# A change to a kernel

A Trainium2 kernel in Tile. Each change is traced through the code before it is run; then its result is given, and at the end why.

## The inputs

From the reference program:

~~~python
D_MODEL = 1024
BATCH = 1
SEQ = 256
DEPTH = 2
DEC_BATCH = 8
DEC_SEQ = 8
PAST_LEN = 2048
PAGE_SIZE = 128
N_MIXERS = 2
N_LAYERS_A = (DEPTH + 1) // 2
N_LAYERS_B = DEPTH // 2
EPS = 1e-6
D_A = 2 * D_MODEL
G_A = 8
DG_A = D_A // G_A
CHUNK_A = 128
H_B = 8
DK_B = D_MODEL // 8
DV_B = 2 * D_MODEL // H_B
D_B = H_B * DV_B
QK_B = 2 * H_B * DK_B
PROJ_B = QK_B + 2 * D_B + 2 * H_B
CONV_B = 4
CHUNK_B = 64
F_BIAS_INIT = 3.0
D_FF = 2816
CONV_F = 3
kernel_name = "hybrid_gmlp_mlstm_convffn_step"
_drawn_inputs = setup_inputs
def setup_inputs(seed: int = 0) -> dict:
    key = jax.random.key(seed)
    ks = jax.random.split(key, 32)
    def nrm(k, shape, scale):
        return jax.random.normal(k, shape, jnp.float32) * scale
    return {
        "x_prompt": nrm(ks[0], (BATCH, SEQ, D_MODEL), 1.0),
        "x_sample": nrm(ks[1], (DEC_BATCH, DEC_SEQ, D_MODEL), 1.0),
        "state_mlstm_C": nrm(ks[2], (N_LAYERS_B, DEC_BATCH, H_B, DK_B, DV_B), 0.1),
        "state_mlstm_n": nrm(ks[3], (N_LAYERS_B, DEC_BATCH, H_B, DK_B), 0.5),
        "state_mlstm_m": nrm(ks[4], (N_LAYERS_B, DEC_BATCH, H_B), 1.0),
        "state_mlstm_conv": nrm(ks[5], (N_LAYERS_B, DEC_BATCH, CONV_B - 1, QK_B), 1.0),
        "state_ffn_conv": nrm(ks[6], (DEPTH, DEC_BATCH, CONV_F - 1, D_FF), 1.0),
        "norm_mix_g": 1.0 + nrm(ks[7], (DEPTH, D_MODEL), 0.02),
        "norm_ffn_g": 1.0 + nrm(ks[8], (DEPTH, D_MODEL), 0.02),
        "final_norm_g": 1.0 + nrm(ks[9], (D_MODEL,), 0.02),
        "a_w_in": nrm(ks[10], (N_LAYERS_A, D_MODEL, 2 * D_A), D_MODEL ** -0.5),
        "a_ln_g": 1.0 + nrm(ks[11], (N_LAYERS_A, D_A), 0.02),
        "a_ln_b": nrm(ks[12], (N_LAYERS_A, D_A), 0.02),
        "a_w_s": nrm(ks[13], (N_LAYERS_A, G_A, CHUNK_A, CHUNK_A), CHUNK_A ** -0.5),
        "a_b_s": 1.0 + nrm(ks[14], (N_LAYERS_A, G_A, CHUNK_A), 0.1),
        "a_w_out": nrm(ks[15], (N_LAYERS_A, D_A, D_MODEL), D_A ** -0.5),
        "b_w_in": nrm(ks[16], (N_LAYERS_B, D_MODEL, PROJ_B), D_MODEL ** -0.5),
        "b_conv_w": nrm(ks[17], (N_LAYERS_B, CONV_B, QK_B), CONV_B ** -0.5),
        "b_conv_b": nrm(ks[18], (N_LAYERS_B, QK_B), 0.02),
        "b_bias_i": nrm(ks[19], (N_LAYERS_B, H_B), 0.1),
        "b_bias_f": F_BIAS_INIT + nrm(ks[20], (N_LAYERS_B, H_B), 0.5),
        "b_gn_g": 1.0 + nrm(ks[21], (N_LAYERS_B, D_B), 0.02),
        "b_w_out": nrm(ks[22], (N_LAYERS_B, D_B, D_MODEL), D_B ** -0.5),
        "f_w_up": nrm(ks[23], (DEPTH, D_MODEL, 2 * D_FF), D_MODEL ** -0.5),
        "f_conv_w": nrm(ks[24], (DEPTH, CONV_F, D_FF), CONV_F ** -0.5),
        "f_conv_b": nrm(ks[25], (DEPTH, D_FF), 0.02),
        "f_w_down": nrm(ks[26], (DEPTH, D_FF, D_MODEL), D_FF ** -0.5),
    }
def setup_inputs(seed=0):
    import zlib
    import numpy as np
    out = dict(_drawn_inputs(seed))
    spreads = {}
    factors = {'final_norm_g': 2.845, 'a_ln_g': 2.909, 'a_ln_b': 2.906, 'b_gn_g': 6.943, 'f_conv_b': 3.72}
    for name, (base, spread) in spreads.items():
        noise = np.random.default_rng([zlib.crc32(name.encode()), seed]).standard_normal(out[name].shape)
        drawn = base * np.exp(spread * noise) if base else spread * noise
        out[name] = __import__('jax').numpy.asarray(drawn.astype(out[name].dtype))
    for name, factor in factors.items():
        out[name] = (out[name] * factor).astype(out[name].dtype)
    return out
~~~

## The kernel

This version passes the check below. Parts that the changes do not touch are left out, as marked.

~~~python
from contextlib import ExitStack, contextmanager
import numpy as np
import concourse.bass as bass
import concourse.bacc as bacc
import concourse.tile as tile
from concourse import mybir
from concourse.bass_utils import run_bass_kernel_spmd
F32 = mybir.dt.float32
F32R = mybir.dt.float32r
AF = mybir.ActivationFunctionType
ALU = mybir.AluOpType
MULT, ADD, SUB, MAX = ALU.mult, ALU.add, ALU.subtract, ALU.max
P = 128
EPS = 1e-6
TP = 256
NB, NS = 8, 8
T = TP + NB * NS
D = 1024
KD = D // P
DA = 2048
KA = DA // P
NH = 8
# ... lines 23 to 25 left out
KF = DFF // P
CW = DV + 2
HV = 160
V_MIX, V_FFN, V_FIN, V_GN, V_LG, V_LB, V_CB, V_FB, V_FW, V_CW = 0, 16, 32, 40, 56, 72, 88, 104, 148, 280
NVEC = V_CW + 64
# ... lines 31 to 34 left out
def weave(t):
    return t.rearrange("p (a b) -> p b a", a=2)
def weave_v(t):
    return t[:, :, :CW // 2].rearrange("p a b -> p b a")
class Net:
    def __init__(self, nc, tc, I, O):
        self.nc, self.tc, self.I, self.O = nc, tc, I, O
# ... lines 42 to 51 left out
    def mm(self, out, lhsT, rhs, start, stop, skip=False):
        self.pin(self.nc.tensor.matmul(out, lhsT, rhs, start=start, stop=stop, skip_group_check=skip))
    def tr(self, out, in_, ident):
        self.pin(self.nc.tensor.transpose(out, in_, ident))
    def mm3(self, out, ah, al, bh, bl, start, stop):
        self.mm(out, ah, bh, start, False)
        self.mm(out, ah, bl, False, False)
        self.mm(out, al, bh, False, stop)
    def weights(self):
        I = self.I
        q = []
        def add(w, b, *groups, k0=0):
            for kn in groups:
                q.append((w, b, k0, kn))
                k0 += kn
        add(I["a_wv"], 0, 4)
        add(I["a_wv"], 4, 4)
        add(I["a_wv"], 0, 4, k0=4)
        for b in range(1, 4):
            add(I["a_wv"], b, 4, 4)
        add(I["a_wv"], 4, 4, k0=4)
        for b in range(5, 16):
            add(I["a_wv"], b, 8)
        for b in range(16):
            add(I["a_win"], b, 8)
        for b in range(KD):
            add(I["a_wo"], b, 8, 8)
        def ffn(l):
            for b in range(2 * KF):
                add(I["f_up"][l], b, 8)
# ... lines 82 to 88 stand in the diff
                if (h, r) == (NH - 1, 4):
                    for k0, n in ((8, 4), (12, 2)):
                        for b in (0, 1):
                            add(I["b_wo"], b, n, k0=k0)
                add(I["b_win"], 6 * h + r, 8)
                for b in self.EARLY_OUT.get((h, r), ()):
                    add(I["b_wo"], b, 8)
        add(I["b_wo"], 2, 6, k0=8)
        add(I["b_wo"], (0, 1, 2), 6, k0=14)
        for b in range(3, KD):
            add(I["b_wo"], b, 8, k0=8)
        ffn(1)
        self.wq = q
        self.loaded, self.halved, self.used = [], [], 0
# ... lines 103 to 105 left out
    def prefetch(self, n, m):
        nc = self.nc
        while len(self.loaded) < min(n, len(self.wq)):
            w, b, k0, kn = self.wq[len(self.loaded)]
            raw = self.wraw.tile([P, 8, P], F32, tag="raw", name="raw")
            if isinstance(b, tuple):
                n = kn // len(b)
                for j, m_ in enumerate(b):
                    self.last_load = nc.sync.dma_start(raw[:, j * n:j * n + n, :], w[m_, :, k0:k0 + n, :])
            else:
                for j, z in ((0, 2), (2, 4)) if len(self.loaded) < 2 else ((0, kn),):
                    self.last_load = self.hold(nc.sync.dma_start(raw[:, j:z, :], w[b, :, k0 + j:k0 + z, :]))
            self.loaded.append(raw)
        while len(self.halved) < min(m, len(self.wq)):
            i = len(self.halved)
            raw, kn = self.loaded[i], self.wq[i][3]
# ... lines 122 to 133 stand in the diff
                    self.hold(nc.vector.tensor_copy(wh[:, a, :], raw[:, a, :]))
                    self.x_parts(0)
                for c in (a, z)[not i:]:
                    self.last_split = self.hold(nc.scalar.copy(wh[:, c, :], raw[:, c, :]))
                for c in (a, z):
                    self.last_low = self.hold(nc.vector.tensor_tensor(wl[:, c, :], raw[:, c, :], wh[:, c, :].bitcast(F32), op=SUB))
                self.halved.append((wh, wl))
                continue
            self.last_split = self.hold(nc.scalar.copy(wh[:, :kn, :], raw[:, :kn, :]))
            self.last_low = nc.vector.tensor_tensor(wl[:, :kn, :], raw[:, :kn, :], wh[:, :kn, :].bitcast(F32), op=SUB)
            self.hold(self.last_low)
            self.halved.append((wh, wl))
    @contextmanager
    def behind_split(self):
        with self.tc.issue_after(self.last_split.ins), self.tc.issue_after(self.last_low.ins):
            yield
    def take(self):
        i = self.used
        self.prefetch(i + 1 + self.AHEAD, i + 1 + self.SPLIT_AHEAD)
        self.used += 1
        wl = self.halved[i]
        self.halved[i] = None
        return wl, self.wq[i][3]
    def chunk(self, ps, rhs, first, last, part=None, mid=None):
        if part is None:
            (wh, wl), kn = self.take()
        else:
# ... lines 161 to 168 stand in the diff
                    self.mm(ps[:, :T], wh[:, k, :], xl, False, False)
                if sweep:
                    self.mm(ps[:, :T], wl[:, k, :], xh, False, last and k == kn - 1)
    def block(self, kt, rhs, ps=None, mid=None):
        if ps is None:
            ps = self.psm.tile([P, 512], F32, tag="pm", name="pm")
        done = 0
        while done < kt:
            kn = self.wq[self.used][3]
            self.chunk(ps, lambda k: rhs(done + k), done == 0, done + kn == kt, mid=mid)
            done += kn
        return ps
    def natural(self, ps, xs, hooks, k):
        while k < KD:
            for f in hooks.get(k, ()):
                f()
            (wh, wl), kn = self.take()
            if self.used <= 2:
                h, l, xx = self.xh[:, 0, :], self.xl[:, 0, :], xs[:, 0, :]
                parts = [[x[:, j:j + 2, :].rearrange("p a b -> p b a") for j in (0, 2)] for x in (wh, wl)]
                for j in (0, 1):
                    for ts, x, w in (((0, 1), h, 0), ((0, 1), l, 0), ((0, 1), h, 1), ((2,), xx, 0), ((2,), xx, 1)):
                        for t in ts:
                            self.mm(ps[t][:, j * TP:(j + 1) * TP], x[:, t * P:(t + 1) * P] if t < 2 else x, parts[w][j],
                                    j == 0 and w == 0 and x is not l, False, skip=True)
                return
            for j in range(0, kn, 4):
                w, u = [x[:, j:j + 4, :].rearrange("p (c a) b -> p c b a", a=2) for x in (wh, wl)]
                h0, h1 = self.xh[:, k, :P], self.xh[:, k, P:TP]
                l0, l1 = self.xl[:, k, :P], self.xl[:, k, P:TP]
                a, z = k == 0, k == KD - 1
                for t, x, y, st, sp in ((0, h0, w, a, False), (1, h1, w, a, False), (0, l0, w, False, False),
                                        (1, l1, w, False, False), (2, xs[:, k, :], w, a, False), (0, h0, u, False, z),
                                        (1, h1, u, False, z), (2, xs[:, k, :], u, False, z)):
                    self.mm(ps[t], x, y, st, sp, skip=True)
                k += 1
    def vec(self, c):
        return self.xv[:, c:c + 1] if c < 16 else self.vecs[:, c:c + 1]
    def norm_block(self, m, gcol):
        nc = self.nc
        x, h, l = self.xT[:, m, :], self.xh[:, m, :], self.xl[:, m, :]
        if gcol != V_MIX:
# ... lines 211 to 213 left out
        self.hold(nc.vector.scalar_tensor_tensor(l, x, g, h.bitcast(F32), op0=MULT, op1=SUB))
    def square_block(self, m, keep=False):
        nc = self.nc
        x = self.xT[:, m, :]
# ... lines 218 to 220 left out
        else:
            self.sq = self.tp.tile([P, T], F32, tag="sq", name="sq", bufs=2)
            self.sq_made = nc.scalar.activation(self.sq, x, AF.Square)
            if not keep:
                self.acc_made = nc.vector.tensor_tensor(self.acc, self.acc, self.sq, op=ADD)
    def tokens(self, a, t):
        return a[:, (0, P, T - P)[t]:(P, TP, T)[t]]
    def norm_cols(self, parts=None, twice=False):
        nc = self.nc
        parts = parts or [self.acc]
        pc = self.psa.tile([P, 512], F32, tag="pa", name="pc")
        pv = pc[:, 0:6].rearrange("p (t e) -> p t e", e=2)
        for t in range(3):
            for i, a in enumerate(parts):
                self.mm(pv[:, t, :], self.tokens(a, t), self.ones[:, :2], i == 0, i == len(parts) - 1)
        rc = self.tp.tile([P, 3], F32, tag="rc", name="rc", bufs=2)
        ms = self.tp.tile([P, 3], F32, tag="ms", name="ms", bufs=2)
        self.mean_made = nc.vector.tensor_scalar(ms, pv[:, :, 0], 1.0 / D, EPS, op0=MULT, op1=ADD)
        if twice:
            self.ms_made = nc.scalar.copy(ms[:64, 2:3], ms[64:, 2:3])
        self.rc_made = nc.gpsimd.tensor_tensor(rc, ms, self.mhalf.to_broadcast([P, 3]), op=ALU.pow)
        self.rc = rc
    def norm_row(self, split=True):
        nc = self.nc
        if not split:
            dg = self.tp.tile([P, T], F32, tag="sq", name="dg", bufs=2)
            pb = self.psa.tile([P, 512], F32, tag="pa", name="pb")
            for t, (c0, cs) in enumerate(((0, slice(0, P)), (P, slice(0, P)), (TP, slice(64, P)))):
                nc.vector.tensor_scalar(dg[:, c0:c0 + cs.stop - cs.start], self.ident[:, cs], self.rc[:, t:t + 1], None, op0=MULT)
            self.mm(pb[:, :T], self.ones, dg, True, True)
            rb = self.tp.tile([P, T], F32, tag="rb", name="rb", bufs=1)
            self.rb_made = nc.scalar.copy(rb, pb[:, :T])
            self.rb = rb
            return
        self.norm_spread(self.norm_diag())
    def norm_diag(self, vector=False):
# ... lines 257 to 263 left out
        nc.vector.tensor_tensor(rcl, self.rc, rcf, op=SUB)
# ... lines 265 to 272 left out
    def norm_spread(self, parts):
        nc = self.nc
        dh, dl = parts
        pb = self.psa.tile([P, 512], F32, tag="pa", name="pb")
        self.mm(pb[:, :T], self.onesr, dh, True, False)
        self.mm(pb[:, :T], self.onesr, dl, False, True)
        rb = self.tp.tile([P, T], F32, tag="rb", name="rb", bufs=1)
        self.rb_made = nc.scalar.copy(rb, pb[:, :T])
        self.rb = rb
    def x_rhs(self, k):
        return self.xh[:, k, :], self.xl[:, k, :]
    def residual(self, m, ps):
        x = self.xT[:, m, :]
        self.nc.vector.tensor_tensor(x, ps[:, :T], x, op=ADD)
# ... lines 287 to 290 left out
    def split_y(self, yh, yl, y):
        self.split(halves(yh), halves(yl), parity(y))
    def split(self, yh, yl, y):
        self.parts = (self.nc.scalar.copy(yh, y), self.nc.vector.tensor_tensor(yl, y, yh.bitcast(F32), op=SUB))
    def layer_a(self):
        nc, tc, I, O = self.nc, self.tc, self.I, self.O
        with tc.tile_pool(name="ya", bufs=1) as yp, tc.tile_pool(name="la", bufs=1) as lp:
# ... lines 298 to 311 left out
            def x_in(k):
                c = slice(16 + k * T, 16 + k * T + T)
                self.hold(nc.sync.dma_start(self.xv[:, c], I["xv"][:, c]))
            def x_parts(k):
                self.norm_block(k, V_MIX)
                nc.gpsimd.tensor_copy(xs[:, k, :64], self.xh[:, k, TP:T])
                nc.gpsimd.tensor_copy(xs[:, k, 64:], self.xl[:, k, TP:T])
# ... lines 319 to 324 left out
            def load_ws():
# ... lines 326 to 328 left out
                for (r, c), (_, z) in (quads, quads[::-1]):
# ... lines 330 to 332 left out
                self.pin(nc.sync.dma_start(bs, I["a_bs"].to_broadcast([P, NH, P])))
                with tc.issue_after(self.rc_made.ins):
                    nc.gpsimd.tensor_tensor(ws, ws, trit.unsqueeze(1).to_broadcast([P, NH, P]), op=MULT)
                    for r, c in quads:
                        nc.gpsimd.tensor_tensor(wss[r, :, c], wss[r, :, c], bdt[r].unsqueeze(1).to_broadcast([64, NH, 64]), op=MULT)
            def row_sums():
                wsh = lp.tile([P, NH, P], F32R, name="wsh")
                wsl = lp.tile([P, NH, P], F32R, name="wsl")
                with self.behind_split():
                    self.split(wsh, wsl, ws)
                for i in range(2):
                    pr = self.psa.tile([P, 512], F32, tag="pa", name="pr")
                    for w, a, z in ((wsh, True, False), (wsl, False, True)):
                        self.mm(pr, self.onesr, w[:, 4 * i:4 * i + 4, :].rearrange("p g t -> p (g t)"), a, z)
                    nc.scalar.copy(rsum[:, 4 * i:4 * i + 4, :].rearrange("p g t -> p (g t)"), pr)
            def group(q, hooks, k=0):
                if q not in vps:
                    pool, tag = (self.psa, "pa") if q % 2 else (self.psm, "pm")
                    vps[q] = [pool.tile([P, 512], F32, tag=tag, name="pv_a") for _ in range(3)]
                self.natural(vps[q], xs, hooks, k)
            def v_out(q):
# ... lines 354 to 357 left out
                for par, r, o in ((0, slice(64, P), slice(0, 64)), (1, slice(0, 64), slice(64, P))):
                    nc.scalar.copy(tmp[r], s4[o, :, par, :])
                    nc.vector.tensor_tensor(tmp[r], s4[r, :, par, :], tmp[r], op=ADD)
# ... lines 361 to 380 left out
            self.pin(nc.sync.dma_start(self.vecs[:, 16:], I["vecs"][:, 16:]))
            group(1, {1: (squares,), 6: (lambda: self.norm_cols(twice=True), lambda: v_out(0))}, 1)
            rows = []
            group(2, {0: (lambda: v_out(1), load_ws), 4: (lambda: rows.append(self.norm_diag()),)})
            group(3, {0: (lambda: self.norm_spread(*rows), lambda: v_out(2))})
# ... lines 386 to 388 left out
            def v_stats():
                for r, o in ((slice(64, P), slice(0, 64)), (slice(0, 64), slice(64, P))):
                    nc.scalar.copy(sts[r, 4:, :], sts[o, :4, :])
                for t in range(3):
                    nc.vector.bn_aggr(mv[:, t, :], st[:, t] if t < 2 else sts)
                nc.vector.tensor_scalar(ve, mv[:, :, 1], EPS, None, op0=ADD)
                nc.gpsimd.tensor_tensor(rs, ve, self.mhalf.to_broadcast([P, 3]), op=ALU.pow)
# ... lines 396 to 401 left out
            def gains_in(q):
# ... lines 403 to 405 left out
                for par, r in enumerate((slice(64, P), slice(0, 64))):
                    self.pin(nc.sync.dma_start(gB[r], I["a_ln_g"][par:par + 1, cs].to_broadcast([64, 512])))
                    self.pin(nc.sync.dma_start(bB[r], I["a_ln_b"][par:par + 1, cs].to_broadcast([64, 512])))
                gains.append((gB, bB))
            def v_rows(q):
# ... lines 411 to 415 left out
                nc.vector.tensor_tensor(bB, bB, gB, op=ADD)
# ... lines 417 to 419 left out
            def mix(b):
                g = b // 2
                pm = self.psa.tile([P, 512], F32, tag="pa", name="pmix")
                for t in range(2):
                    self.mm(pm[:, t * P:(t + 1) * P], v[:, t, b * P:(b + 1) * P], ws[:, g, :], True, True)
                if b % 2 == 0:
                    self.mm(pm[:, TP:TP + P], vs[:, g, :], wss[:, g, :], True, True)
                    ms[g] = pm[:, TP:TP + 64]
                    ms[g, 1] = pm[:, TP + 64:TP + P]
                sm = ms.pop((g, 1)) if b % 2 else ms.pop(g)
                b2 = lp.tile([P, 1, P], F32, tag="b2", name="b2", bufs=2)
                nc.vector.scalar_tensor_tensor(b2, rsum[:, g:g + 1, :], self.vec(V_LB + b), bs[:, g:g + 1, :], op0=MULT, op1=ADD)
                y = self.tp.tile([P, T], F32, tag="yf", name="y_a", bufs=2)
                lg = self.vec(V_LG + b)
                nc.vector.scalar_tensor_tensor(
                    y[:, :TP].rearrange("p (c t) -> p c t", c=2), pm[:, :TP].rearrange("p (c t) -> p c t", c=2), lg,
                    b2.to_broadcast([P, 2, P]), op0=MULT, op1=ADD)
                nc.vector.scalar_tensor_tensor(
                    y[:, TP:].rearrange("p (b t) -> p b t", b=NB), sm.rearrange("p (b t) -> p b t", b=NB), lg,
                    b2[:, :, :NS].to_broadcast([P, NB, NS]), op0=MULT, op1=ADD)
# ... lines 440 to 446 stand in the diff
                if b == 0:
                    row_sums()
                    v_stats()
                t = lp.tile([P, T], F32, tag="ur", name="ur", bufs=2)
                nc.vector.tensor_tensor(halves(t), parity(ps[:, :T]), halves(self.rb), op=MULT)
                u = lp.tile([P, T], F32, tag="u", name="u", bufs=6)
                nc.scalar.activation(u, t, AF.Gelu_apprx_tanh)
                us[b] = u
                if 2 <= b < 2 + len(tables):
                    with tc.issue_after(self.last_load.ins):
                        nc.sync.dma_start(*tables[b - 2])
                if b in (9, 12):
                    gains_in(b // 3 - 3)
# ... lines 460 to 468 left out
            for m in range(KD):
                self.residual_norm(m, self.block(KA, rhs), V_FFN)
                if m in (1, 3):
                    v_rows(m // 2)
    def ffn(self, l, gnext):
        nc, tc, I, O = self.nc, self.tc, self.I, self.O
        NPAD = 2 + TP + 10 * NB
        NC = NPAD - 2
        with tc.tile_pool(name=f"yf{l}", bufs=1) as yp, tc.tile_pool(name=f"lf{l}", bufs=1) as lp:
            yh = yp.tile([P, KF, T], F32R, name=f"yh_f{l}")
            yl = yp.tile([P, KF, T], F32R, name=f"yl_f{l}")
            stt = self.fst[l]
            nst = lp.tile([P, KF, 18], F32, name=f"fns{l}")
            pads = []
            for i in range(3):
                pd = lp.tile([P, NPAD], F32, name=f"fpad{l}_{i}")
                nc.gpsimd.memset(pd[:, 0:2], 0.0)
                pads.append(pd)
            gls = {}
            def conv(b, ps):
# ... lines 489 to 491 left out
                nc.vector.tensor_tensor(pd[:, 2:258], ps[:, :TP], self.rb[:, :TP], op=MULT)
                nc.vector.tensor_tensor(ps_[:, :, 2:10], ps[:, TP:T].rearrange("p (b e) -> p b e", e=8),
                                        self.rb[:, TP:].rearrange("p (b e) -> p b e", e=8), op=MULT)
# ... lines 495 to 499 left out
                for i in (1, 2):
                    nc.vector.scalar_tensor_tensor(cv, pd[:, i:i + NC], self.vec(w + i * KF), cv, op0=MULT, op1=ADD)
                gl = lp.tile([P, T], F32, tag="gl", name="fgl", bufs=4)
                nc.scalar.activation(gl[:, :TP], cv[:, :TP], AF.Gelu_apprx_tanh)
                nc.scalar.activation(gl[:, TP:].rearrange("p (b e) -> p b e", e=8),
                                     cv[:, 256:].rearrange("p (b e) -> p b e", e=10)[:, :, 2:10], AF.Gelu_apprx_tanh)
                gls[b] = gl
            def gate(b, ps):
                gl = gls.pop(b)
                y = self.tp.tile([P, T], F32, tag="yf", name="y_f", bufs=2)
                nc.vector.tensor_tensor(y, ps[:, :T], self.rb, op=MULT)
                nc.vector.tensor_tensor(y, y, gl, op=MULT)
                self.split_y(yh[:, b, :], yl[:, b, :], y)
            for i in range(KF // 2):
                b = 2 * i
                p0 = self.block(KD, self.x_rhs)
                if i == 0:
# ... lines 517 to 523 stand in the diff
                    conv(b, p0)
                    conv(b + 1, self.block(KD, self.x_rhs))
                gate(b, self.block(KD, self.x_rhs) if i else p2)
                gate(b + 1, self.block(KD, self.x_rhs))
            nc.sync.dma_start(O["f_state"][l], nst)
            rhs = lambda k: (yh[:, k, :], yl[:, k, :])
            if gnext is not None:
                for m in range(KD):
                    self.residual_norm(m, self.block(KF, rhs), gnext)
            else:
                self.final(lambda m: self.block(KF, rhs), lp)
    def final(self, block, lp):
        nc, O = self.nc, self.O
        xg = lp.tile([P, KD, T], F32, name="xg")
        def gain(m, c=slice(0, T)):
            return nc.scalar.activation(xg[:, m, c], self.xT[:, m, c], AF.Copy, scale=self.vec(V_FIN + m))
        last = KD - 1
        for m in range(last):
            self.residual(m, block(m))
            self.square_block(m)
            gain(m)
        ps = block(last)
        x = self.xT[:, last, :]
        sq = self.tp.tile([P, T], F32, tag="sq", name="sq", bufs=2)
        pcs = [self.psa.tile([P, 512], F32, tag="pa", name="pc") for _ in range(3)]
# ... lines 549 to 551 left out
        rows = {}
        def turn(t, m0, m1):
            if t not in rows:
                pool, tag = ((self.psm, "pm"), (self.psa, "pa"))[t]
                rows[t] = [pool.tile([P, 512], F32, tag=tag, name="pt") for _ in range(2)]
            for m in range(m0, m1):
                self.tr(rows[t][m // 4][:, m % 4 * P:(m % 4 + 1) * P], xg[:, m, cols[t]], self.ident)
        def power(a, z):
            nc.gpsimd.tensor_tensor(rc[:, a:z], ms[:, a:z], self.mhalf.to_broadcast([P, z - a]), op=ALU.pow)
        for t in range(3):
            self.mm(pcs[t][:, :2], self.tokens(self.acc, t), self.ones[:, :2], True, False)
        for c in cols:
            self.pin(nc.vector.tensor_tensor(x[:, c], ps[:, c], x[:, c], op=ADD))
            self.pin(nc.scalar.activation(sq[:, c], x[:, c], AF.Square))
        self.pin(gain(last, cols[0]))
        self.pin(gain(last, slice(P, T)))
        turn(0, 0, 2)
        for t in range(3):
            self.mm(pcs[t][:, :2], self.tokens(sq, t), self.ones[:, :2], False, True)
            self.pin(nc.vector.tensor_scalar(ms[:, t:t + 1], pcs[t][:, :1], 1.0 / D, EPS, op0=MULT, op1=ADD))
# ... lines 572 to 576 left out
        def out(t, a, z, make):
            b, o = a // 512, a % 512
            self.pin(make(y[:, t, a:z], rows[t][b][:, o:o + z - a], rc[:, t:t + 1]))
# ... lines 580 to 584 left out
        pb = self.psm.tile([P, 512], F32, tag="pm", name="pb")
        self.mm(pb[:, :64], rc[:, 2:3].to_broadcast([P, P]), self.ident[:, 64:], True, True)
        ys = lp.tile([P, KD, 64], F32, name="y_s")
        self.pin(nc.vector.tensor_tensor(ys, xg[:, :, TP:], pb[:, :64].unsqueeze(1).to_broadcast([P, KD, 64]), op=MULT))
        nc.sync.dma_start(O["y"][:, 2 * D:], ys)
    def layer_b(self):
        nc, tc, I, O = self.nc, self.tc, self.I, self.O
        mm, mm3 = self.mm, self.mm3
# ... lines 593 to 595 left out
        with ExitStack() as ctx:
            lp = ctx.enter_context(tc.tile_pool(name="lb", bufs=1))
            stt, mk = self.bst, self.mk
# ... lines 599 to 605 left out
            for i in range(3):
                pd = lp.tile([P, NPAD], F32, name=f"bpad{i}")
                nc.gpsimd.memset(pd[:, 0:3], 0.0)
                pads.append(pd)
# ... lines 610 to 613 left out
            def apart(x):
                return x.rearrange("p (j e) -> p j e", e=32)[:, :, :16]
            def gates(rp):
                bif, rst, selr = self.bif, self.rst, self.selr
                RS = rp.tile([P, 384], F32, name="RS")
                nc.gpsimd.memset(RS, 0.0)
                nc.gpsimd.memset(X.bitcast(F32), 0.0)
                m0 = bif[:8, 1:1 + NB]
                def row(name, n=T):
                    return rp.tile([8, n], F32, name=name)
                b, m, aM, g = [row("g" + str(i)) for i in range(4)]
                zi, az = [rp.tile([40, T], F32, name=n) for n in ("zi", "az")]
                ig, z, az = zi[:8], zi[32:], az[32:]
# ... lines 627 to 642 stand in the diff
                with tc.issue_after(first.ins):
# ... lines 644 to 652 stand in the diff
                with tc.issue_after(ln.ins):
                    nc.scalar.activation(mo[:, 0:1], bif[:8, 0:1], AF.Tanh)
                v_epi(0, 0, p1)
                state_in(0)
                low = qk_epi(0, 1, self.block(KD, self.x_rhs))
                nc.vector.tensor_tensor_scan(b, rst[32:, 0, :], az, 0.0, op0=MULT, op1=SUB)
                nc.vector.tensor_tensor(a, ig, b, op=SUB)
                nc.vector.tensor_copy(aM, a)
                nc.vector.tensor_scalar(aM[:, 0:1], a[:, 0:1], 0.0, None, op0=MAX)
                nc.vector.tensor_tensor(aM[:, TP::NS], a[:, TP::NS], m0, op=MAX)
                nc.vector.tensor_tensor_scan(M, rst[:8, 1, :], aM, -1e30, op0=ADD, op1=MAX)
                nc.vector.tensor_tensor(m, b, M, op=ADD)
                nc.gpsimd.tensor_copy(mo[:, 0:1], m[:, TP - 1:TP])
# ... lines 666 to 668 left out
                nc.vector.tensor_tensor(seg(wi[:, :64]), m0.unsqueeze(2).to_broadcast([8, NB, NS]), seg(M[:, TP:]), op=SUB)
                nc.vector.tensor_tensor(wi[:, 64:72], m0, ML, op=SUB)
                nc.scalar.activation(Xf[:, T:392], wi, AF.Exp)
                nc.sync.dma_start(I["rows"], Xf)
                nc.vector.tensor_copy(X[0:8], Xf)
                nc.vector.tensor_tensor(X[32:40], Xf, X[0:8].bitcast(F32), op=SUB)
                nc.vector.tensor_scalar(gnh, self.vecs[:, V_GN:V_GN + 16], 0.5, None, op0=MULT)
                nc.vector.tensor_scalar(g[:, :TP], a[:, :TP], M[:, TP - 1:TP], None, op0=SUB)
                nc.vector.tensor_tensor(seg(g[:, TP:]), seg(a[:, TP:]), ML.unsqueeze(2).to_broadcast([8, NB, NS]), op=SUB)
# ... lines 678 to 682 left out
                v_epi(0, 1, self.block(KD, self.x_rhs))
                state_in(0)
                o_epi(0, 0, self.block(KD, self.x_rhs))
                with tc.issue_after(low.ins):
                    ps = self.block(KD, self.x_rhs)
                pt = self.psm.tile([P, 512], F32, tag="pm", name="pt")
# ... lines 689 to 694 left out
            S = [dict() for _ in range(NH)]
            Y = {}
            def qk_epi(h, j, ps):
                s = S[h]
                blk = j * NH + h
                pd = pads[(2 * h + j) % 3]
                ps_ = pd[:, 259:].rearrange("p (b e) -> p b e", e=11)
                nc.gpsimd.tensor_copy(ps_[:, :, 0:3], stt[:, blk, :].rearrange("p (b e) -> p b e", e=3))
                nc.vector.tensor_tensor(pd[:, 3:259], ps[:, :TP], self.rb[:, :TP], op=MULT)
                nc.vector.tensor_tensor(ps_[:, :, 3:11], seg(ps[:, TP:T]), seg(self.rb[:, TP:]), op=MULT)
                nc.gpsimd.tensor_copy(nst[:, blk, 0:24].rearrange("p (b e) -> p b e", e=3), ps_[:, :, 8:11])
                nc.gpsimd.tensor_copy(nst[:, blk, 24:27], pd[:, 256:259])
                cv = lp.tile([P, NC], F32, tag="cv", name="bcv", bufs=2)
                w = V_CW + blk
                nc.scalar.activation(cv, pd[:, 0:NC], AF.Identity, scale=self.vec(w), bias=self.vec(V_CB + blk))
                for i in (1, 2, 3):
                    nc.vector.scalar_tensor_tensor(cv, pd[:, i:i + NC], self.vec(w + 16 * i), cv, op0=MULT, op1=ADD)
# ... lines 712 to 714 left out
                nc.vector.scalar_tensor_tensor(qs[:, :TP], th[:, :TP], 1.0, cv[:, :TP], op0=ADD, op1=MULT)
                tv, c_ = [x[:, 256:].rearrange("p (b e) -> p b e", e=11)[:, :, 3:11] for x in (th, cv)]
                nc.vector.scalar_tensor_tensor(seg(qs[:, TP:T]), tv, 1.0, c_, op0=ADD, op1=MULT)
# ... lines 718 to 721 left out
                if j:
                    nc.scalar.copy(qs[:, T:384], qs[:, TP:T])
                self.split(hh, ll, qs[:, :n])
                s["qk"[j]] = (qs, hh, ll)
                return self.parts[1]
            def v_epi(h, j, ps):
                vT = lp.tile([P, 384], F32, tag="vT", name="vTb", bufs=2)
                nc.scalar.copy(vT[:, :T], ps[:, :T])
                made = nc.scalar.copy(vT[:, T:384], ps[:, TP:T])
                if h == 1 and not j:
                    self.behind(S[h]["th"], made)
                S[h].setdefault("vT", []).append(vT)
            def rows_in(h):
                mb = hp.tile([P, 392], F32, tag="Mb", name="Mb", bufs=3)
                nc.sync.dma_start(mb, I["rows"][h:h + 1, :].to_broadcast([P, 392]))
                S[h]["rows"] = mb
            def scores(h):
# ... lines 739 to 741 left out
                pb = s["rows"] if h else self.psa.tile([P, 512], F32, tag="pa", name="pMb")
                sc = self.psa.tile([P, 512], F32, tag="pa", name="psc")
                mm3(sc[:, :TP], kh, kl, qh, ql, True, True)
                mm(sc[:, TP:384], k[:, P:TP], q[:, P:TP], True, True)
                mm(sc[:, 384:448], k[:, TP:384], q[:, TP:T], True, True)
                if not h:
                    mm(pb[:, :392], sel, X, True, True)
# ... lines 749 to 772 left out
                self.split(Ph[:, :384], Pl, Pf[:, :384])
                self.split(apart(Ps[:64, 0, :]), apart(Ps[:64, 1, :]), pairs(Pf[:64, 384:]))
                both = Ps.rearrange("p i (j e) -> p i j e", e=32)[:, :, :, :16]
                nc.scalar.copy(both[64:], both[:64])
                s["P"] = (Ph, Pl, dec)
            def v_nat(h):
                s = S[h]
                pv = [self.psa.tile([P, 512], F32, tag="pa", name="pv") for _ in range(2)]
# ... lines 781 to 824 left out
            def k_mask(h):
                _, _, kgs, kgz = S[h]["kg"]
# ... lines 827 to 850 left out
                num = [self.psa.tile([P, 512], F32, tag="pa", name="num") for _ in range(2)] + [s["num2"]]
# ... lines 852 to 894 left out
            def state_prompt(h):
                s = S[h]
                kgh, kgl, _, _ = s["kg"]
                pc = self.psa.tile([P, 512], F32, tag="pa", name="pCp")
# ... lines 899 to 930 left out
                    pt = self.psa.tile([P, 512], F32, tag="pa", name="phn")
# ... lines 932 to 945 left out
            with tc.tile_pool(name="rows", bufs=1) as rp:
                gates(rp)
            hp = ctx.enter_context(tc.tile_pool(name="hb", bufs=1))
# ... lines 949 to 962 left out
            for i in range(2):
                dns.append(hp.tile([P, 3], F32, name=f"dn{i}"))
                mvs.append(hp.tile([P, 3, 2], F32, name=f"mv{i}"))
            def blk():
                return self.block(KD, self.x_rhs)
            part, done = {}, {}
            def begin(m):
                new = m not in part
                if new:
                    part[m], done[m] = self.psm.tile([P, 512], F32, tag="pm", name="pm"), 8
                n = self.wq[self.used][3]
                self.chunk(part[m], lambda k: Y[done[m] + k], new, False)
                done[m] += n
            for h in range(NH):
# ... lines 977 to 979 left out
                if h:
                    qk_epi(h, 0, blk())
                    early(h, 0)
                    qk_epi(h, 1, blk())
# ... lines 984 to 986 left out
                    ps = blk()
# ... lines 988 to 993 left out
                    v_epi(h, 1, blk())
# ... lines 995 to 1000 left out
                if h == 1:
                    o_epi(h, 0, blk())
# ... lines 1003 to 1011 left out
                if h > 1 and not last:
                    o_epi(h, 0, blk())
# ... lines 1014 to 1026 left out
                if h and not last:
                    o_epi(h, 1, blk())
# ... lines 1029 to 1046 left out
            ps = blk()
# ... lines 1048 to 1054 left out
            o_epi(h, 1, self.block(KD, self.x_rhs, self.psa.tile([P, 512], F32, tag="pa", name="pm")))
# ... lines 1056 to 1058 left out
            updates.append(state_sample(h, 1, True))
            for m in range(KD):
                ps = part.get(m)
                if ps is None:
                    ps = self.block(8, lambda k: Y[8 + k])
                else:
                    if m == 0:
                        rest = self.take()[0]
# ... lines 1067 to 1072 left out
    def run(self):
        nc, tc, I, O = self.nc, self.tc, self.I, self.O
        with tc.tile_pool(name="const", bufs=1) as cp, tc.tile_pool(name="xp", bufs=1) as xp, \
                tc.tile_pool(name="wraw", bufs=4) as wraw, tc.tile_pool(name="wsp", bufs=3) as wsp, \
                tc.tile_pool(name="tp", bufs=2) as tp, \
                tc.tile_pool(name="psm", bufs=3, space=bass.MemoryType.PSUM) as psm, \
                tc.tile_pool(name="psa", bufs=5, space=bass.MemoryType.PSUM) as psa:
            self.wraw, self.wsp, self.tp, self.psm, self.psa = wraw, wsp, tp, psm, psa
            self.xv = xp.tile([P, 16 + KD * T], F32, name="xT")
            self.xT = self.xv[:, 16:].rearrange("p (k t) -> p k t", k=KD)
            self.xh = xp.tile([P, KD, T], F32R, name="xh")
            self.xl = xp.tile([P, KD, T], F32R, name="xl")
            self.vecs = cp.tile([P, NVEC], F32, name="vecs")
            self.ident = cp.tile([P, P], F32, name="ident")
            self.ones = cp.tile([P, P], F32, name="ones")
            self.mhalf = cp.tile([P, 1], F32, name="mhalf")
            self.fst = [cp.tile([P, KF, 16], F32, name=f"fst{l}") for l in range(2)]
            self.bst = cp.tile([P, 16, 24], F32, name="bst")
            self.bif = cp.tile([40, 1 + NB], F32, name="bif")
# ... lines 1092 to 1097 stand in the diff
            self.prefetch(2, 0)
            nc.vector.memset(self.mhalf, -0.5)
            warm = cp.tile([P, 1], F32, name="warm")
            nc.scalar.activation(warm, self.mhalf, AF.Gelu_apprx_tanh)
            nc.vector.memset(self.ones, 1.0)
            self.onesr = cp.tile([P, P], F32R, name="onesr")
            nc.gpsimd.memset(self.onesr.bitcast(F32), 1.0)
            pw = psa.tile([P, 512], F32, tag="pa", name="pw")
            one = nc.const_aps.tensor(1.0, [P, 512], mybir.dt.bfloat16)
# ... lines 1107 to 1112 stand in the diff
            self.low_last = False
            self.ffn(1, None)
def _blocks(w, order=None):
    K, N = w.shape
    b = w.reshape(K // P, P, N // P, P).transpose(2, 1, 0, 3)
    return np.ascontiguousarray(b if order is None else b[order])
def _cols(v):
    return v.reshape(-1, P).T
def _lay_out(i):
    a = {}
    x = np.concatenate([i["x_prompt"].reshape(TP, D), i["x_sample"].reshape(NB * NS, D)])
    a["vecs"] = np.ascontiguousarray(np.concatenate(
        [_cols(i[n]) for n in ("norm_mix_g", "norm_ffn_g", "final_norm_g", "b_gn_g", "a_ln_g", "a_ln_b", "b_conv_b", "f_conv_b",
                               "f_conv_w", "b_conv_w")], axis=1))
    a["xv"] = np.ascontiguousarray(np.concatenate([a["vecs"][:, :16], x.reshape(T, KD, P).transpose(2, 1, 0).reshape(P, KD * T)], axis=1))
    w = _blocks(i["a_w_in"][0])
    a["a_win"] = np.ascontiguousarray(w[:16])
    v = w[16:].reshape(4, 4, P, 4, 2, P).transpose(0, 3, 2, 4, 1, 5).reshape(4, 4, P, 2, 2, P, 2)
    a["a_wv"] = np.ascontiguousarray(v.transpose(0, 1, 2, 3, 4, 6, 5).reshape(16, P, 8, P))
    a["a_wo"] = _blocks(i["a_w_out"][0])
    ws = i["a_w_s"][0]
    a["a_ws"] = np.ascontiguousarray(ws.transpose(2, 0, 1))
    a["a_wss"] = np.ascontiguousarray(np.tile(ws[:, :NS, :NS].transpose(2, 0, 1), (NB, 1, NB)))
    a["a_bs"] = i["a_b_s"].reshape(1, NH, P)
    for n in ("a_ln_g", "a_ln_b"):
        a[n] = np.ascontiguousarray(i[n].reshape(NH, 2, P).transpose(1, 0, 2)).reshape(2, NH * P)
    order = []
    for p in range(KF // 2):
        order += [2 * p, 2 * p + 1, KF + 2 * p, KF + 2 * p + 1]
    a["f_up"] = np.stack([_blocks(i["f_w_up"][l], order) for l in range(2)])
    a["f_dn"] = np.stack([_blocks(i["f_w_down"][l]) for l in range(2)])
    a["f_state"] = np.ascontiguousarray(i["state_ffn_conv"].reshape(2, 16, KF, P).transpose(0, 3, 2, 1))
    order = []
    for h in range(NH):
# ... lines 1147 to 1157 stand in the diff
    a["b_if"][32:, 0] = i["b_bias_f"][0]
    a["b_state"] = np.ascontiguousarray(i["state_mlstm_conv"][0].reshape(24, 16, P).transpose(2, 1, 0))
    C = i["state_mlstm_C"][0]
    n = i["state_mlstm_n"][0]
    c0 = np.zeros((NH, P, NB, CW), C.dtype)
    c0[..., :DV] = C.transpose(1, 2, 0, 3)
    c0[..., DV] = n.transpose(1, 2, 0)
    a["C0"] = c0
    f = np.float32
    a["ident"] = np.eye(P, dtype=f)
    s = np.arange(P)
    a["trit"] = (s[:, None] <= s[None, :]).astype(f)
    q = np.arange(64)
    a["bdt"] = ((q[:, None] // NS == q[None, :] // NS) & (q[:, None] <= q[None, :])).astype(f)
    seg = np.zeros((40, 2, T), f)
# ... lines 1173 to 1177 left out
    sel = np.zeros((P, P), f)
    sel[[0, 32]] = 1.0
    a["sel"] = sel
    b, q = np.arange(NB), s // 32
    m = (s[:, None] % 32) // NS == b[None, :] % 4
    a["blk"] = (m & ((q[:, None] < 2) | (q[:, None] == 2 + b[None, :] // 4))).astype(f)
    return a
_OUTS = dict(y=(P, KD * T), chunk_v=(2, 64, NH * P), f_state=(2, P, KF, 18), b_state=(P, 16, 27), Cp=(NH, P, CW),
             Cs=(NH, P, NB, CW), m=(8, 9))
def kernel(**inputs):
    arrays = _lay_out({k: np.asarray(v) for k, v in inputs.items()})
    nc = bacc.Bacc("TRN2", target_bir_lowering=False, num_devices=1)
    I = {k: nc.dram_tensor("in_" + k, v.shape, F32, kind="ExternalInput").ap() for k, v in arrays.items()}
    I["rows"] = nc.dram_tensor("rows", (NH, 392), F32).ap()
# ... lines 1192 to 1196 left out
    c = np.ascontiguousarray
    y = np.concatenate([o["y"][:, :D], o["y"][:, D:2 * D], o["y"][:, 2 * D:].reshape(P, KD, T - TP).transpose(2, 1, 0).reshape(T - TP, D)])
    fs = o["f_state"].transpose(0, 3, 2, 1).reshape(2, 18, DFF)
    bs = o["b_state"].transpose(2, 1, 0).reshape(27, DA)
    return (c(y[:TP]).reshape(1, TP, D), c(y[TP:]).reshape(NB, NS, D),
            c(o["Cp"][:, :, :DV]).reshape(1, 1, NH, DK, DV), c(o["Cp"][:, :, DV]).reshape(1, 1, NH, DK), c(o["m"][:, 0]).reshape(1, 1, NH),
            c(bs[24:]).reshape(1, 1, 3, DA), c(fs[:, 16:]).reshape(2, 1, 2, DFF),
            c(o["chunk_v"].reshape(2, 64, NH, P).transpose(1, 2, 0, 3)).reshape(1, NB, NS, DA),
            c(o["Cs"][..., :DV].transpose(2, 0, 1, 3)).reshape(1, NB, NH, DK, DV), c(o["Cs"][..., DV].transpose(2, 0, 1)).reshape(1, NB, NH, DK),
            c(o["m"][:, 1:].T).reshape(1, NB, NH),
            c(bs[:24]).reshape(1, NB, 3, DA), c(fs[:, :16]).reshape(2, NB, 2, DFF))
~~~

## The check

Each version is built for the chip and then run in the instruction-level simulator with its race detector on. The run must end, and the outputs must be finite and agree with the reference within bounds. A version can fail by a data race, a semaphore race, a deadlock, NaN or inf, wrong values, a read of memory that it has not written, or a refusal by the build. The simulator fills memory that was never written with NaN and refuses most reads of bytes that still belong to an earlier tile. Tile gives a tile its slot at its first write; tiles of one tag take their slots in the order in which the code first writes them, while other ready work may be reordered; a deadlock over slots is found when the kernel is built.

## Change 1, to the kernel above

~~~diff
--- before.py
+++ after.py
@@ -82,7 +82,6 @@
             for b in range(KD):
                 add(I["f_dn"][l], b, 8, 7, 7)
         ffn(0)
-        add(I["b_wg"], 0, 8)
         for h in range(NH):
             for r in range(6):
                 r = (0, 2, 1, 3, 4, 5)[r] if h == 0 else r
@@ -122,12 +121,6 @@
             self.loaded[i] = None
             wh = self.wsp.tile([P, 8, P], F32R, tag="wh", name="wh")
             wl = self.wsp.tile([P, 8, P], F32R, tag="wl", name="wl")
-            if self.wq[i][0] is self.I["b_wg"]:
-                nc.scalar.copy(wh[:, :, 64:], raw[:, :, 64:])
-                nc.scalar.copy(wl[:, :, :64], raw[:, :, :64])
-                nc.vector.tensor_tensor(wl[:, :, 64:], raw[:, :, 64:], wh[:, :, 64:].bitcast(F32), op=SUB)
-                self.halved.append((None, wl))
-                continue
             if i < 2:
                 a, z = slice(0, 2), slice(2, 4)
                 if not i:
@@ -161,8 +154,9 @@
             (wh, wl), kn = part
         for sweep in ((0, 1) if self.low_last else (2,)):
             for k in range(kn):
-                if mid and k == mid[0] and sweep != 1:
-                    mid[1]()
+                for k_, s_, do in mid or ():
+                    if k == k_ and (s_ == sweep or sweep == 2):
+                        do()
                 xh, xl = [weave(x) for x in rhs(k)]
                 if sweep != 1:
                     self.mm(ps[:, :T], wh[:, k, :], xh, first and k == 0, False)
@@ -440,7 +434,7 @@
                 nc.vector.tensor_tensor(y, y, us.pop(b), op=MULT)
                 self.split_y(yh[:, b, :], yl[:, b, :], y)
             tables = ((self.fst[0], I["f_state"][0]), (self.bst, I["b_state"]), (self.rst, I["seg"]), (self.selr, I["sel"]),
-                      (self.bif, I["b_if"]), (self.mk, I["blk"]), (self.fst[1], I["f_state"][1]))
+                      (self.bif, I["b_if"]), (self.gate, I["b_wg"]), (self.mk, I["blk"]), (self.fst[1], I["f_state"][1]))
             mixed = 0
             for b in range(16):
                 ps = self.block(KD, self.x_rhs)
@@ -517,7 +511,7 @@
                     self.norm_cols()
                     p1 = self.block(KD, self.x_rhs)
                     rows = self.norm_diag()
-                    p2 = self.block(KD, self.x_rhs, mid=(2, lambda: self.norm_spread(rows)))
+                    p2 = self.block(KD, self.x_rhs, mid=((2, 0, lambda: self.norm_spread(rows)),))
                     conv(b, p0)
                     conv(b + 1, p1)
                 else:
@@ -627,16 +621,20 @@
                 Xf = row("Xf", 392)
                 a, M = RS[0:8, 0:T], Xf[:, 0:T]
                 wi = row("wi", 72)
-                pg = self.psm.tile([P, 512], F32, tag="pm", name="pg")
-                (_, wg), _ = self.take()
-                for k in range(KD):
-                    mm(pg[:, :T], wg[:, k, :], weave(self.xh[:, k, :]), k == 0, False)
-                    mm(pg[:, :T], wg[:, k, :], weave(self.xl[:, k, :]), False, k == KD - 1)
-                gr = rp.tile([64, T], F32, name="gr")
-                nc.scalar.copy(gr, pg[64:, :T])
-                gr_made = nc.vector.tensor_tensor(gr, pg[:64, :T], gr, op=ADD)
+                pg = self.psa.tile([P, 512], F32, tag="pa", name="pg")
+                pz = self.psa.tile([P, 512], F32, tag="pa", name="pz")
+                grh, grl = [rp.tile([P, T], F32R, name=n) for n in ("grh", "grl")]
+                def shares():
+                    for k in range(0, KD, 4):
+                        for j in range(4):
+                            mm(pg[32 * j:32 * j + 32, :T], self.wg[:, k + j, :], self.xT[:, k + j, :], k == 0, k > 0, skip=True)
+                    self.split(grh, grl, pg[:, :T])
+                def add_up():
+                    for g_ in (grh, grl):
+                        mm(pz[:, :T], self.gsum, g_, g_ is grh, g_ is grl)
                 with tc.issue_after(self.acc_made.ins):
-                    p0 = self.block(KD, self.x_rhs, mid=(2, lambda: self.norm_cols(twice=True)))
+                    p0 = self.block(KD, self.x_rhs, mid=((0, 1, shares), (0, 1, lambda: self.norm_cols(twice=True))))
+                gr_made = self.parts[1]
                 self.behind(gr_made, self.mean_made)
                 with tc.issue_after(self.ms_made.ins):
                     first = nc.scalar.copy(sel, selr)
@@ -644,9 +642,9 @@
                     nc.scalar.activation(mo[:, 0:1], bif[:8, 0:1], AF.Softplus)
                 rows = self.norm_diag(True)
                 with tc.issue_after(self.sq_made.ins):
-                    p1 = self.block(KD, self.x_rhs, mid=(6, lambda: self.norm_spread(rows)))
+                    p1 = self.block(KD, self.x_rhs, mid=((3, 0, add_up), (2, 1, lambda: self.norm_spread(rows))))
                 state_in(0)
-                nc.vector.tensor_tensor(zi, gr[:40], self.rb[:40, :], op=MULT)
+                nc.vector.tensor_tensor(zi, pz[:40, :T], self.rb[:40, :], op=MULT)
                 qk_epi(0, 0, p0)
                 nc.vector.tensor_scalar(zi, zi, bif[:, 0:1], None, op0=ADD)
                 ln = nc.scalar.activation(az, z, AF.Softplus, scale=-1.0)
@@ -1092,6 +1090,9 @@
             self.rst = cp.tile([40, 2, T], F32, name="rst")
             self.selr = cp.tile([P, P], F32, name="selr")
             self.mk = cp.tile([P, NB], F32, name="mk")
+            self.gate = cp.tile([P, 2 * P], F32, name="gate")
+            self.wg = cp.tile([P, KD, 32], F32, name="wg")
+            self.gsum = cp.tile([P, P], F32R, name="gsum")
             self.weights()
             self.strict = True
             self.hold(nc.sync.dma_start(self.xv[:, :16 + T], I["xv"][:, :16 + T]))
@@ -1107,6 +1108,11 @@
             for i in range(7):
                 self.mm(pw, one[:, :P], one, True, True)
             self.layer_a()
+            raw = self.gate[:, :P].rearrange("p (k e) -> p k e", e=16)
+            nc.gpsimd.memset(self.wg[:, :, 16:], 0.0)
+            gain = self.xv[:, V_MIX + 8:V_MIX + 16]
+            nc.vector.tensor_tensor(self.wg[:, :, :16], raw, gain.unsqueeze(2).to_broadcast([P, KD, 16]), op=MULT)
+            nc.scalar.copy(self.gsum, self.gate[:, P:])
             self.ffn(0, V_MIX + 8)
             self.low_last = True
             self.layer_b()
@@ -1147,11 +1153,11 @@
         order += [h, NH + h, 16 + 2 * h, 17 + 2 * h, 32 + 2 * h, 33 + 2 * h]
     w = i["b_w_in"][0]
     a["b_win"] = _blocks(w[:, :48 * P], order)
-    g = np.zeros((KD, P, P), w.dtype)
-    for c in (0, 64):
-        g[:, :, c:c + 8] = w[:, 48 * P:48 * P + 8].reshape(KD, P, 8)
-        g[:, :, c + 32:c + 40] = w[:, 48 * P + 8:].reshape(KD, P, 8)
-    a["b_wg"] = np.ascontiguousarray(g.transpose(1, 0, 2))[None]
+    g = np.zeros((P, 2 * P), w.dtype)
+    g[:, :P] = w[:, 48 * P:].reshape(KD, P, 16).transpose(1, 0, 2).reshape(P, P)
+    for r in range(P):
+        g[r, P + r % 8 + 32 * (r // 8 % 2)] = 1.0
+    a["b_wg"] = g
     a["b_wo"] = _blocks(i["b_w_out"][0])
     a["b_if"] = np.zeros((40, 1 + NB), w.dtype)
     a["b_if"][:8] = np.concatenate([i["b_bias_i"].T, i["state_mlstm_m"][0].T], axis=1)
~~~

### Trace

1. The hunks, in order.
 - `weights`: the queue entry `(I["b_wg"], 0, 8)` goes.
 - `prefetch`: the `b_wg` branch (`wl` only) goes.
 - `chunk`: `mid` becomes triples (k, sweep, call).
 - `tables`: gains `(self.gate, I["b_wg"])` at index 5, so there are 8 entries.
 - `ffn`: `mid` is put in the new form.
 - `gates`: `pg` and `pz` come from `psa` tag "pa"; `grh`, `grl` [128,320] F32R replace `gr`; `shares` and `add_up` are new; `zi` reads `pz`.
 - `run`: new tiles `gate` (1 KiB per partition), `wg` (1 KiB) and `gsum` (512 B), with their writers between `layer_a` and `ffn(0)`.
 - `_lay_out`: `b_wg` becomes [128,256].

2. Queue and taking. The old `take()` in `gates` went with the old entry, so the next `take` after `ffn(0)` is `b_win` block 0 for `p0`. Counts agree: one entry removed, one take removed. Every remaining entry gets a full `wh`, `wl` pair; no consumer of `(None, wl)` is left.

3. The `mid` loop. In `ffn(0)`, does the single triple fire once? For `(2,0,…)`, were `low_last` False, the only sweep is 2 and the test `sweep == 2` passes at k=2. In layer B `low_last` is True, so sweeps 0 and 1 run: `(0,1,shares)` and `(0,1,norm_cols)` fire at sweep 1, k=0; `(3,0,add_up)` at sweep 0, k=3; `(2,1,norm_spread)` at sweep 1, k=2. Each `b_win` entry has kn=8, so `block` runs one chunk and nothing fires twice. `ffn(1)` comes after `self.low_last = False`. Closed.

4. Host layout. `w[:, 6144:]` is 16 columns, since PROJ_B = 2048+4096+16. The reshape (8,128,16), transposed to (128,8,16), matches `raw` as `(k e)`, e=16. Columns 0..7 are the input gate, 8..15 the forget gate. The gain is `xv[:, 8:16]`, which is `norm_mix_g` row 1, the gain that `ffn(0, V_MIX + 8)` applies in `xh`. `vec(c)` also takes c<16 from `xv`, so those bytes are the loaded ones.

5. Who writes the new tiles? `gate` is loaded whole at b=7 (`tables[5]`). `wg[:, :, :16]` is written by VectorE and `wg[:, :, 16:]` by a GpSimd memset, so all 32 columns are written. `gsum` is a ScalarE copy of `gate[:, P:]`, whose 128 columns were all built from zeros and ones. All are traced before `shares`, so Tile orders the reads. With 8 tables, 2<=b<10 stays inside the 16 blocks. The host name `b_wg` has the tile's shape.

6. Does `xT` have the same token order as `weave(xh)`? `residual` adds `ps[:, :T]` straight to `xT`, and `conv` and `qk_epi` read `ps[:, :TP]` as consecutive tokens beside `rb[:, :TP]`. Both show the woven product to be in plain token order, the order of `xT`. The branch in `norm_block` for other gains is left out, but the uses fix its result. So `xT` times (gain·w) is the old unnormalised product, and `rb` still scales it afterwards. `xT[:, m]` is last written by the residual of `ffn(0)`; the read is tracked.

7. `shares` by hand. k=0: j=0..3 write partitions 0–31, 32–63, 64–95, 96–127 with start True, stop False, from blocks 0..3. k=4: the same quadrants from blocks 4..7, start False, stop True. Could one start wipe another's sum? The Trainium skill's PSUM page says that on trn2 a starting matmul clears the bank only on the quadrants it writes, and that groups in different quadrants of one bank are independent. M=32 fills a quadrant exactly. Different column tiles may share a bank; the restriction is on row tiles, and all four use rows 0–127. Output starts 0/32/64/96 are the column positions that the TensorE page names. Both operands are plain F32, K=128, N=320 ≤ 512.

8. `split(grh, grl, pg[:, :T])`: all 128 partitions and 320 columns are written, rows 16–31 of each quadrant with zeros. ScalarE reads PSUM into SBUF; VectorE takes one PSUM input and one SBUF input. Both read the bank, and Tile serialises two engines on one bank.

9. `add_up`: `gsum` row r has its one at r%8 + 32·(r//8%2). r=0→0, r=8→32, r=40→32, r=127→39. Row 127 has e=31, where the value is zero; rows e=16..31 add zeros. So `pz[0:8]` sums the input gates, `pz[32:40]` the forget gates, and the other partitions are zero. `ig = zi[:8]` and `z = zi[32:]` match. grh starts, grl stops; one bank, one group. `zi` reads `pz[:40]` and `rb[:40]`, the latter set by `norm_spread` inside `p1`. Order holds.

10. `gr_made = self.parts[1]`: does another split replace `self.parts` between? After `shares` come `norm_cols` and the remaining matmuls; `take` ran before the loop and does not call `split`. So it is the `grl` subtraction.

11. Can a cycle form? `behind(gr_made, mean_made)` orders two VectorE instructions; its body is left out. If `grl` follows the mean, the mean needs only the `pc` matmuls, which precede `add_up`. If the mean follows `grl`, `grl` needs only `shares`. Neither needs `add_up`. `issue_after(acc_made)` points at an instruction of `ffn(0)`; `issue_after(sq_made)` likewise. No backward edge.

12. PSUM slots: first writes on "pa" are `pg`, `pc`, `pz`, `pb`, four of five slots. `pg` frees after `grl`, `pc` after the mean, `pb` after the `rb` copy, `pz` after `zi`. A release can wait on a later "pa" tile, as `pz` does on `pb` through `rb`, but the four fit in the five slots. "pm" loses one tile, which only helps.

13. Space: const grows by 2560 B per partition; the "rows" pool grows by 2560−1280 = 1280 B and closes before "hb". The total cannot be formed from the printed lines.

14. Values: plain F32 shares, a high/low split of the sums, and exact ones in `gsum` keep the precision. The riskiest new access is four column tiles accumulating in one bank in `pg`, closed by the per-quadrant clearing in step 7. No fault stands; the remaining doubt is space and the fourth column position in the builder. The forecast is a pass.

Verdict before the run: it passes the check (chance of passing: 80 in 100).

### Result

The version passed the check.

## Why change 1 passed

A near version read memory that it had not written, or went out of bounds:

~~~text
RuntimeError: Attempt to read data for sbuf tensor vecs_79 (id: 9) accessed memory that's uninitialized
~~~

From that version to this one:

~~~diff
--- before.py
+++ after.py
@@ -1111,5 +1111,5 @@
             raw = self.gate[:, :P].rearrange("p (k e) -> p k e", e=16)
             nc.gpsimd.memset(self.wg[:, :, 16:], 0.0)
-            gain = self.vecs[:, V_MIX + 8:V_MIX + 16]
+            gain = self.xv[:, V_MIX + 8:V_MIX + 16]
             nc.vector.tensor_tensor(self.wg[:, :, :16], raw, gain.unsqueeze(2).to_broadcast([P, KD, 16]), op=MULT)
             nc.scalar.copy(self.gsum, self.gate[:, P:])
~~~

The place most easily broken is the gain folded into the gate weights. `gain = self.xv[:, V_MIX + 8:V_MIX + 16]` takes columns 8 to 15, which the host fills from `vecs[:, :16]` and the kernel loads with `self.hold(nc.sync.dma_start(self.xv[:, :16 + T], ...))`.

The near version differs in that one line: it read the same columns of `self.vecs`. The only load of that tile printed is `self.vecs[:, 16:]`, so its first 16 columns stay unwritten, and the simulator stopped with "sbuf tensor vecs_79 ... uninitialized". `vec(c)` makes the same choice: `self.xv` for c below 16. The rule comes from the code and the message: for most reads, this VectorE one included, a column must be written under the tile that is read.

The other risk is `shares`: four groups start in one bank, on partitions 0, 32, 64 and 96. By the Trainium skill's PSUM page, a starting matmul clears bits only in the quadrants that it writes, so 32 output partitions each keep the groups apart. `pz` is then written on all 128 partitions before `zi` reads 40 of them.

The trace in hindsight. The forecast was right. Step 4 decided it: it placed columns 8 to 15 in `xv`, "so those bytes are the loaded ones", which is exactly where the near version failed. It did not name the unloaded columns of `vecs`, and step 14 named `pg` as the riskiest access instead.

Recounted: 6144+16 columns, 8 table entries at b from 2 to 9, `gsum` row 127 to column 39, 1024+1024+512 = 2560 B, rows 2×1280−1280 = 1280 B. One statement is false: step 1 puts the writers of all three new tiles between `layer_a` and `ffn(0)`, but `gate` is loaded inside `layer_a`, at b=7, as step 5 says; the order of the reads is not affected.

Step 6 inferred the token order from the uses, and steps 6 and 11 rested on left-out lines of `norm_block` and `behind`. The pass settles, for build and simulator, the doubts about space and the column position at 96; a chip run is not run.

To carry over. When a change reads a constant from a table kept in two tiles, check which columns each load fills, and read only columns loaded under that tile's own name.
